# A change to a kernel

A Trainium2 kernel in raw Bass for eight cores. Each change is traced through the code before it is run; then its result is given, and at the end why.

## The inputs

From the reference program:

~~~python
D_MODEL = 1024
BATCH = 8
SEQ = 4096
DEPTH = 1
CTX_LEN = 256
GRID_W = 64
EPS = 1e-6
CHUNK = 128
A_GROUPS = 8
A_WIDTH = 1024
A_GROUP_DIM = A_WIDTH // A_GROUPS
N_HEADS = 16
N_KV_HEADS = 4
HEAD_DIM = 64
B_WIDTH = N_HEADS * HEAD_DIM
KV_WIDTH = N_KV_HEADS * HEAD_DIM
WINDOW = 128
BLOCK = 128
ROPE_BASE = 10000.0
N_EXPERTS = 16
CAPACITY_FACTOR = 2
D_EXPERT = 2048
OFF_U = 0
OFF_VA = OFF_U + A_WIDTH
OFF_Q = OFF_VA + A_WIDTH
OFF_K = OFF_Q + B_WIDTH
OFF_VB = OFF_K + KV_WIDTH
OFF_GATE = OFF_VB + KV_WIDTH
IN_COLS = OFF_GATE + 2 * D_MODEL
def setup_inputs(seed: int = 0) -> dict:
    key = jax.random.key(seed)
    ks = jax.random.split(key, 24)
    f32 = jnp.float32
    D = D_MODEL
    def nrm(k, shape, s):
        return jax.random.normal(k, shape, f32) * s
    return {
        "x": nrm(ks[0], (BATCH, SEQ, D), 1.0),
        "c": nrm(ks[1], (BATCH, D), 1.0),
        "ctx": nrm(ks[2], (BATCH, CTX_LEN, D), 1.0),
        "c_ctx": nrm(ks[3], (D,), 1.0),
        "w_ada": nrm(ks[4], (DEPTH, D, 6 * D), 0.3 * D ** -0.5),
        "b_ada": nrm(ks[5], (DEPTH, 6 * D), 0.02),
        "norm1_g": 1.0 + nrm(ks[6], (DEPTH, D), 0.05),
        "w_in": nrm(ks[7], (DEPTH, D, IN_COLS), D ** -0.5),
        "b_merge_gate": nrm(ks[8], (DEPTH, 2 * D), 0.02),
        "gmlp_ln_g": 1.0 + nrm(ks[9], (DEPTH, A_WIDTH), 0.05),
        "gmlp_ln_b": nrm(ks[10], (DEPTH, A_WIDTH), 0.02),
        "w_spatial": nrm(ks[11], (DEPTH, A_GROUPS, CHUNK, CHUNK), CHUNK ** -0.5),
        "b_spatial": nrm(ks[12], (DEPTH, A_GROUPS, CHUNK), 0.02),
        "attn_sink": nrm(ks[13], (DEPTH, N_HEADS), 0.5),
        "w_proj_a": nrm(ks[14], (DEPTH, A_WIDTH, D), A_WIDTH ** -0.5),
        "w_proj_b": nrm(ks[15], (DEPTH, B_WIDTH, D), B_WIDTH ** -0.5),
        "w_out": nrm(ks[16], (DEPTH, D, D), D ** -0.5),
        "norm2_g": 1.0 + nrm(ks[17], (DEPTH, D), 0.05),
        "w_router": nrm(ks[18], (DEPTH, D, N_EXPERTS), D ** -0.5),
        "w_exp_gate": nrm(ks[19], (DEPTH, N_EXPERTS, D, D_EXPERT), D ** -0.5),
        "w_exp_up": nrm(ks[20], (DEPTH, N_EXPERTS, D, D_EXPERT), D ** -0.5),
        "w_exp_down": nrm(ks[21], (DEPTH, N_EXPERTS, D_EXPERT, D), D_EXPERT ** -0.5),
        "final_g": 1.0 + nrm(ks[22], (D,), 0.05),
    }
~~~

## The kernel

This version passes the check below. Parts that the changes do not touch are left out, as marked.

~~~python
import numpy as np
from contextlib import ExitStack
import concourse.bass as bass
import concourse.mybir as mybir
from concourse.bass_utils import run_bass_kernel_spmd
F32 = mybir.dt.float32
BF16 = mybir.dt.bfloat16
I32 = mybir.dt.int32
AF = mybir.ActivationFunctionType
ALU = mybir.AluOpType
AX = mybir.AxisListType
D = 1024
L = 4096
NT = 32
CTX = 256
NE = 16
CAP = 512
# ... lines 18 to 22 left out
        self.sem = sem
        self.n = 0
    def inc(self, inst):
        self.n += 1
        return inst.then_inc(self.sem, 1)
def _build():
    nc = bass.Bass("TRN2", target_bir_lowering=False)
    pe, act, dve, pool, sp = nc.tensor, nc.scalar, nc.vector, nc.gpsimd, nc.sync
    KIN = "ExternalInput"
    def din(name, shape, dt=F32):
        return nc.dram_tensor(name, list(shape), dt, kind=KIN).ap()
    x_d = din("x", [L, D])
    ctx_d = din("ctx", [CTX, D])
    cc_d = din("cc", [128, 8, 2])
    wada_d = din("w_ada", [D, 6 * D])
    badafp_d = din("bada_fp", [128, 16])
    badabc_d = din("bada_bc", [128, 4 * D])
    n1g_d = din("n1g_fp", [128, 8])
    n2g_d = din("n2g_bc", [128, D])
    fg_d = din("fg_bc", [128, D])
    lng_d = din("lng_bc", [128, D])
    lnb_d = din("lnb_bc", [128, D])
    bmg_d = din("bmg_bc", [128, 2 * D])
    wsT_d = din("wsT", [128, 8, 128])
    wsP_d = din("wsP", [128, 8, 128])
    bs_d = din("bs_pg", [128, 8])
    sink_d = din("sink_bc", [128, 16])
    wr_d = din("wr", [128, 8, NE])
    win_d = din("w_in", [D, 5632])
    wpa_d = din("w_proj_a", [D, D])
    wpb_d = din("w_proj_b", [D, D])
    wout_d = din("w_out", [D, D])
    weg_d = din("w_exp_gate", [NE, D, DE])
    weu_d = din("w_exp_up", [NE, D, DE])
    wed_d = din("w_exp_down", [NE, DE, D])
    cos_d = din("rope_cos", [128, NT, 2, 16])
    sin_d = din("rope_sin", [128, NT, 2, 16])
# ... lines 60 to 67 stand in the diff
    h2_d = nc.dram_tensor("h2_s", [L, D], BF16, kind="Internal").ap()
    aff_d = nc.dram_tensor("aff_s", [L, NE], F32, kind="Internal").ap()
    wg_s = nc.dram_tensor("wg_s", [NE, 4, 128, 8, 512], BF16, kind="Internal").ap()
    wu_s = nc.dram_tensor("wu_s", [NE, 4, 128, 8, 512], BF16, kind="Internal").ap()
    wd_s = nc.dram_tensor("wd_s", [NE, 128, 16, D], BF16, kind="Internal").ap()
    g1_s = nc.dram_tensor("g1_s", [128, D], F32, kind="Internal").ap()
    sem = nc.alloc_semaphore
    V = Own(sem("dve_own"))
    A = Own(sem("act_own"))
    def rows(t):
        return slice(t * 128, (t + 1) * 128)
    def half(h):
        return slice(h * 512, (h + 1) * 512)
    def join(engines, targets):
        for e in engines:
            for s, v in targets:
                e.wait_ge(s, v)
    def dve_rstd(st, ci, co, n=1, sc=8):
        v = st[:, sc:sc + n]
        ti = st[:, sc + n:sc + 2 * n].bitcast(I32)
        tt = st[:, sc + 2 * n:sc + 3 * n]
        y = st[:, co:co + n]
        V.inc(dve.tensor_scalar(out=v, in0=st[:, ci:ci + n], scalar1=1.0 / D, scalar2=EPS, op0=ALU.mult, op1=ALU.add))
        V.inc(dve.tensor_single_scalar(out=ti, in_=v.bitcast(I32), scalar=1, op=ALU.arith_shift_right)
              ._wait_ge(V.sem, V.n))
        V.inc(dve.tensor_scalar(out=y.bitcast(I32), in0=ti, scalar1=-1.0, scalar2=float(0x5f3759df), op0=ALU.mult,
                                op1=ALU.add)._wait_ge(V.sem, V.n))
        for _ in range(3):
            V.inc(dve.tensor_tensor(out=tt, in0=y, in1=y, op=ALU.mult)._wait_ge(V.sem, V.n))
            V.inc(dve.tensor_tensor(out=tt, in0=tt, in1=v, op=ALU.mult)._wait_ge(V.sem, V.n))
            V.inc(dve.tensor_scalar(out=tt, in0=tt, scalar1=-0.5, scalar2=1.5, op0=ALU.mult, op1=ALU.add)
                  ._wait_ge(V.sem, V.n))
            V.inc(dve.tensor_tensor(out=y, in0=y, in1=tt, op=ALU.mult)._wait_ge(V.sem, V.n))
# ... lines 101 to 112 left out
    def pool_cast_to(upto):
        while cast_n[0] < min(upto, 160):
            ex, j = divmod(cast_n[0], 10)
            if j < 8:
                u = j // 2
                src, dst = (wgv, wg_s) if j % 2 == 0 else (wuv, wu_s)
                i = pool.dma_start(out=dst[ex, u], in_=src[ex, :, :, u * 512:(u + 1) * 512])
            else:
                c = slice((j - 8) * 8, (j - 7) * 8)
# ... lines 122 to 124 left out
    with ExitStack() as top:
        uniq = [0]
        def sb(stack, name, shape, dt=F32):
            uniq[0] += 1
            return stack.enter_context(nc.sbuf_tensor("s%d_%s" % (uniq[0], name), list(shape), dt))
        ident_f = sb(top, "ident_f", [128, 128])
        ident_b = sb(top, "ident_b", [128, 128], BF16)
        A1 = sb(top, "A1", [128, 8, 2])
        B1 = sb(top, "B1", [128, 8, 2])
# ... lines 134 to 140 stand in the diff
        ps = [top.enter_context(nc.psum_tensor("ps%d" % i, [128, 512], F32)) for i in range(8)]
        def bank_b(i):
            return ps[i][:].bitcast(BF16)
        p1w = ExitStack()
        w1 = sb(p1w, "w1", [128, 8, 3072], BF16)
        wpa = sb(p1w, "wpa", [128, 8, D], BF16)
        wsT = sb(p1w, "wsT", [128, 8, 128], BF16)
        s_w1 = sem("w1_loaded")
        def pool_w1():
# ... lines 150 to 168 left out
        with ExitStack() as ph:
# ... lines 170 to 182 left out
            def stage0_sp():
                sp.dma_start(out=ident_f[:], in_=ident_d).then_inc(s_ident, 16)
                for dst, src in ((cc, cc_d), (bada_fp, badafp_d), (bada_bc, badabc_d), (n1g, n1g_d), (n2g, n2g_d)):
                    sp.dma_start(out=dst[:], in_=src).then_inc(s_c0, 16)
# ... lines 187 to 212 left out
            def stage0_dve():
# ... lines 214 to 218 left out
                for k in range(8):
                    dve.tensor_copy(out=sc_rep[:, k, :], in_=sc[:, k, 0:1].to_broadcast([128, 128])).then_inc(s_screp, 1)
# ... lines 221 to 232 left out
                V.inc(dve.tensor_tensor(out=A1[:], in0=A1[:], in1=n1g[:].unsqueeze(2).to_broadcast([128, 8, 2]),
                                        op=ALU.mult)._wait_ge(V.sem, V.n))
# ... lines 235 to 237 left out
                V.inc(dve.tensor_tensor(out=A2_bc[:], in0=A2_bc[:], in1=n2g[:], op=ALU.mult)._wait_ge(V.sem, V.n))
# ... lines 239 to 252 left out
        with ExitStack() as ph:
# ... lines 254 to 277 left out
            def stage1_sp():
                join([sp], end0)
                for dst, src in ((wsP, wsP_d), (bs, bs_d), (lng, lng_d), (lnb, lnb_d), (bga, bmg_d[:, 0:D])):
                    sp.dma_start(out=dst[:], in_=src).then_inc(s_c1, 16)
# ... lines 282 to 290 left out
            def act_square(t):
# ... lines 292 to 294 left out
                act.activation(out=xhats[t % 2][:], in_=xts[t % 3][:], func=AF.Square,
                               accum_out=sm[t % 3][:, 0:1]).then_inc(s_psq, 1)
            def act_T(t, g):
# ... lines 298 to 300 left out
                for j in range(4):
                    k = 4 * g + j
                    i = act.activation(out=hTs[t % 2][:, k, :], in_=ps[g][:, j * 128:(j + 1) * 128], func=AF.Identity,
                                       bias=B1[:, k, 0:1], scale=A1[:, k, 0:1])
                i.then_inc(s_aact, 1)
            def act_v(t, h):
# ... lines 307 to 309 left out
                act.activation(out=vs[:, half(h)], in_=ps[2 + h][:], func=AF.Gelu_apprx_tanh,
                               accum_out=sm[t % 3][:, 2 + h:3 + h]).then_inc(s_aact, 1)
            def act_vsq(t):
                act.wait_ge(s_adve, 3 * t + 1)
                act.wait_ge(s_aact, 9 * t + 4)
                act.activation(out=junk[:], in_=vs[:], func=AF.Square, bias=sm[t % 3][:, 4:5],
                               accum_out=sm[t % 3][:, 5:6]).then_inc(s_aact, 1)
# ... lines 317 to 321 left out
            def act_ga(t, h):
                act.wait_ge(s_adve, 3 * t + 2 + h)
                act.activation(out=gas[t % 3][:, half(h)], in_=gas[t % 3][:, half(h)], func=AF.Tanh,
                               scale=0.5).then_inc(s_aact, 1)
            def act_yaT(t, g):
# ... lines 327 to 329 left out
                act.activation(out=yaT[:, 4 * g:4 * g + 4, :].rearrange("p a b -> p (a b)"), in_=bank_b(6 + g)[:, 0:512],
                               func=AF.Copy).then_inc(s_cact, 1)
# ... lines 332 to 428 left out
            def dve_pro(t):
                st = sm[t % 3]
# ... lines 431 to 433 left out
                dve.tensor_scalar(out=xhats[t % 2][:], in0=xts[t % 3][:], scalar1=st[:, 1:2], scalar2=None,
                                  op0=ALU.mult).then_inc(s_px, 1)
            def dve_ln(t):
                st = sm[t % 3]
# ... lines 438 to 440 left out
                dve.tensor_scalar(out=st[:, 4:5], in0=st[:, 4:5], scalar1=-1.0 / D, scalar2=None,
                                  op0=ALU.mult).then_inc(s_adve, 1)
# ... lines 443 to 450 left out
            def dve_mix(t, h):
# ... lines 452 to 454 left out
                dve.tensor_tensor(out=t1[:, half(h)], in0=ps[4 + h][:], in1=lng[:, half(h)], op=ALU.mult).then_inc(s_bdve, 1)
# ... lines 456 to 459 left out
                dve.tensor_tensor(out=yas[t % 2][:, half(h)], in0=t1[:, half(h)], in1=us[t % 2][:, half(h)],
                                  op=ALU.mult).then_inc(s_bdve, 1)
            def dve_ma(t, h):
# ... lines 463 to 466 left out
                dve.scalar_tensor_tensor(out=mas[t % 2][:, half(h)], in0=gas[t % 3][:, half(h)], scalar=1.0,
                                         in1=ps[6 + h][:], op0=ALU.add, op1=ALU.mult).then_inc(s_cdve, 1)
            def dve_ga(t, h):
# ... lines 470 to 472 left out
                dve.tensor_tensor(out=gas[t % 3][:, half(h)], in0=ps[2 + h][:], in1=bga[:, half(h)],
                                  op=ALU.add).then_inc(s_adve, 1)
# ... lines 475 to 533 left out
        s_3pe, s_3act, s_3dve = sem("rt_pe"), sem("rt_act"), sem("rt_dve")
# ... lines 535 to 537 left out
        NC_ = 2
        with ExitStack() as ph:
# ... lines 540 to 573 left out
            lg = sb(ph, "lg", [128, NE])
            lg2 = sb(ph, "lg2", [128, NE])
# ... lines 576 to 596 left out
            def sp_x2(n):
# ... lines 598 to 602 left out
                src = ctx_d[rows(n), :] if n < NC_ else x_d[rows(n - NC_), :]
# ... lines 604 to 638 left out
            def take(which, banks, s, v):
# ... lines 640 to 814 left out
            def act_sq2(n):
# ... lines 816 to 818 left out
                act.activation(out=xhats[n % 2][:], in_=xts[n % 2][:], func=AF.Square,
                               accum_out=smA[n % 3][:, 0:1]).then_inc(s_2sq, 1)
            def act_T2(n, g):
# ... lines 822 to 831 left out
                for j in range(4):
                    k = 4 * g + j
                    i = act.activation(out=hT[:, k, :], in_=ps[qb(n, g)][:, j * 128:(j + 1) * 128], func=AF.Identity,
                                       bias=B1[:, k, col:col + 1], scale=A1[:, k, col:col + 1])
                i.then_inc(s_qact, 1)
            def act_q(t, h):
# ... lines 838 to 841 left out
                act.activation(out=qsb[:, half(h)], in_=ps[qb(n, 2 + h)][:], func=AF.Copy).then_inc(s_qact, 1)
            def act_kv(n):
# ... lines 844 to 857 left out
                act.activation(out=qsb[:, 1024:1280], in_=KV[:, 0:256], func=AF.Copy).then_inc(s_qact, 1)
                act.activation(out=Vd[:, :, 0:64], in_=KV[:, 256:512].rearrange("p (h d) -> p h d", h=4),
                               func=AF.Copy).then_inc(s_qact, 1)
            def act_KT(n):
# ... lines 862 to 866 left out
                act.activation(out=KT[:].rearrange("p a b -> p (a b)"), in_=bank_b(qb(n, 3 if ctx else 5))[0:64, 0:512],
                               func=AF.Copy).then_inc(s_qact, 1)
            def act_QT(t, h4):
# ... lines 870 to 873 left out
                act.activation(out=QTs[t % 3][:, h4 * 4:h4 * 4 + 4, :].rearrange("p a b -> p (a b)"),
                               in_=bank_b(qb(n, 6 + h4))[0:64, 0:512], func=AF.Copy).then_inc(s_qact, 1)
# ... lines 876 to 881 left out
            def act_exp(t, kvh, i):
# ... lines 883 to 885 left out
                act.activation(out=PTs[(kvh % 2) * 5 + i][:], in_=ps[s_bank(t, use_qk(t, kvh, i))][:], func=AF.Exp,
                               scale=0.125).then_inc(s_exp, 1)
            def act_ybT(t, g):
# ... lines 889 to 892 left out
                act.activation(out=ybTs[t % 2][:, 4 * g:4 * g + 4, :].rearrange("p a b -> p (a b)"),
                               in_=bank_b(s_bank(t, 4 * nk + 4 + g))[:, 0:512], func=AF.Copy).then_inc(s_tya, 1)
            def act_gb(t, h):
                act.wait_ge(s_2dve, 8 * t + 1 + h)
                act.activation(out=gb[:, half(h)], in_=gb[:, half(h)], func=AF.Tanh, scale=0.5).then_inc(s_2act, 1)
            def act_mgT(t, g):
# ... lines 899 to 901 left out
                act.activation(out=mgT[:, 4 * g:4 * g + 4, :].rearrange("p a b -> p (a b)"), in_=bank_b(6 + g)[:, 0:512],
                               func=AF.Copy).then_inc(s_2act, 1)
            def act_x1sq(t):
# ... lines 905 to 908 left out
                act.activation(out=h2fs[t % 2][:], in_=xres[:], func=AF.Square,
                               accum_out=smBs[t % 2][:, 2:3]).then_inc(s_2act, 1)
            def act_h2T(t, g):
# ... lines 912 to 914 left out
                act.activation(out=h2T[:, 4 * g:4 * g + 4, :].rearrange("p a b -> p (a b)"), in_=ps[7][:],
                               func=AF.Copy).then_inc(s_3act, 1)
            def act_rexp(t):
                act.wait_ge(s_3dve, 3 * t + 1)
                act.activation(out=lg[:], in_=ps[7][:, 0:NE], func=AF.Exp, bias=smBs[t % 2][:, 4:5],
                               accum_out=smBs[t % 2][:, 5:6]).then_inc(s_3act, 1)
# ... lines 921 to 972 left out
            def dve_pro2(n):
                st = smA[n % 3]
# ... lines 975 to 977 left out
                dve.tensor_scalar(out=xhats[n % 2][:], in0=xts[n % 2][:], scalar1=st[:, 1:2], scalar2=None,
                                  op0=ALU.mult).then_inc(s_2px, 1)
# ... lines 980 to 987 left out
            def dve_rope(t, j):
# ... lines 989 to 995 left out
                dve.tensor_tensor(out=tv[0], in0=x1, in1=cb, op=ALU.mult).then_inc(s_rdve, 1)
# ... lines 997 to 1000 left out
                dve.tensor_tensor(out=d1, in0=tv[0], in1=tv[1], op=ALU.subtract).then_inc(s_rdve, 1)
                dve.tensor_tensor(out=tv[3], in0=x2, in1=cb, op=ALU.mult).then_inc(s_rdve, 1)
                dve.wait_ge(s_rdve, base + 3)
                dve.wait_ge(s_rpool, pb + 2)
                dve.tensor_tensor(out=d2, in0=tv[2], in1=tv[3], op=ALU.add).then_inc(s_rdve, 1)
            def dve_QT(t, h4):
# ... lines 1007 to 1010 left out
                dve.tensor_copy(out=QTs[t % 3][:, h4 * 4:h4 * 4 + 4, :].rearrange("p a b -> p (a b)"),
                                in_=bank_b(qb(n, 6 + h4))[0:64, 0:512]).then_inc(s_qdve, 1)
            def dve_mask(t, kvh, i):
                mi = keys(t)[i][2]
                if mi is not None:
                    pt = PTs[(kvh % 2) * 5 + i]
                    dve.wait_ge(s_exp, sc_at(t, kvh, i))
                    dve.tensor_tensor(out=pt[:], in0=pt[:], in1=mask[:, mi, :], op=ALU.mult).then_inc(s_msk, 1)
            def dve_yb(t, kvh):
# ... lines 1020 to 1026 left out
                V.inc(dve.reciprocal(out=den[:, 4:8], in_=den[:, 0:4])._wait_ge(V.sem, V.n))
# ... lines 1028 to 1030 left out
                dve.tensor_tensor(out=yb[:, kvh * 256:(kvh + 1) * 256].rearrange("p (r d) -> p r d", r=4),
                                  in0=ov[:, :, 0:64], in1=den[:, 4:8].unsqueeze(2).to_broadcast([128, 4, 64]),
                                  op=ALU.mult).then_inc(s_yb, 1)
            def dve_gb(t, h):
# ... lines 1035 to 1037 left out
                dve.tensor_tensor(out=gb[:, half(h)], in0=ps[6][:], in1=bgb[:, half(h)], op=ALU.add).then_inc(s_2dve, 1)
            def dve_mg(t, h):
# ... lines 1040 to 1043 left out
                dve.scalar_tensor_tensor(out=h2fs[t % 2][:, half(h)], in0=gb[:, half(h)], scalar=1.0, in1=ps[6 + h][:],
                                         op0=ALU.add, op1=ALU.mult).then_inc(s_2dve, 1)
            def dve_x1(t, h):
                dve.wait_ge(s_2pe, 8 * t + 7 + h)
                dve.wait_ge(s_xres, 16 * (t + 1))
                dve.tensor_tensor(out=xres[:, half(h)], in0=ps[6 + h][:], in1=xres[:, half(h)],
                                  op=ALU.add).then_inc(s_2dve, 1)
            def dve_h2(t):
                st = smBs[t % 2]
                dve.wait_ge(s_2act, 5 * t + 5)
                dve_rstd(st, 2, 3)
                dve.wait_ge(V.sem, V.n)
                dve.scalar_tensor_tensor(out=h2fs[t % 2][:], in0=xres[:], scalar=st[:, 3:4], in1=A2_bc[:], op0=ALU.mult,
                                         op1=ALU.mult).then_inc(s_2dve, 1)
                dve.wait_ge(s_2dve, 8 * t + 7)
                dve.tensor_tensor(out=h2fs[t % 2][:], in0=h2fs[t % 2][:], in1=B2_bc[:], op=ALU.add).then_inc(s_2dve, 1)
            def dve_route(t):
                st = smBs[t % 2]
                dve.wait_ge(s_3pe, 3 * t + 3)
                V.inc(dve.tensor_reduce(out=st[:, 4:5], in_=ps[7][:, 0:NE], axis=AX.X, op=ALU.max))
                dve.wait_ge(V.sem, V.n)
                dve.tensor_scalar(out=st[:, 4:5], in0=st[:, 4:5], scalar1=-1.0, scalar2=None,
                                  op0=ALU.mult).then_inc(s_3dve, 1)
# ... lines 1067 to 1078 stand in the diff
                        11: (3, 0), 12: (3, 1), 13: (3, 2)}
                if r in plan:
                    kvh, p = plan[r]
                    for i in ((0, 1), (2, 3), (4,))[p]:
                        if i < nk:
                            dve_mask(t, kvh, i)
                elif r in (6, 10, 14, 15):
                    dve_yb(t, (6, 10, 14, 15).index(r))
            def stage2_dve():
                join([dve], end1)
                for k in range(8):
# ... lines 1090 to 1092 left out
                    dve.scalar_tensor_tensor(out=wo[:, k, :], in0=xts[k % 2][:], scalar=0.5, in1=g1_bc[:], op0=ALU.mult,
                                             op1=ALU.mult).then_inc(s_wo, 1)
# ... lines 1095 to 1132 left out
            def pool_rope(t, j):
# ... lines 1134 to 1138 left out
                pool.tensor_tensor(out=tv[1], in0=x2, in1=sn, op=ALU.mult).then_inc(s_rpool, 1)
                pool.tensor_tensor(out=tv[2], in0=x1, in1=sn, op=ALU.mult).then_inc(s_rpool, 1)
            def pool_mg(t, h):
# ... lines 1142 to 1145 left out
                pool.tensor_tensor(out=mgb[:, half(h)], in0=h2fs[t % 2][:, half(h)], in1=mat[:, half(h)],
                                   op=ALU.add).then_inc(s_2pool, 1)
# ... lines 1148 to 1152 left out
            def stage2_pool():
                join([pool], end1)
# ... lines 1155 to 1170 left out
                        pool_rope(i, 2)
                    if 0 <= i - 3 < NT:
                        pool_h2b(i - 3)
                pool_cast_to(160)
            stage2_sp()
            stage2_pe()
            stage2_act()
            stage2_dve()
            stage2_pool()
# ... lines 1180 to 1314 stand in the diff
        s_xe = [sem("xe%d_gathered" % i) for i in range(2)]
        s_ag = [sem("affg%d_gathered" % i) for i in range(3)]
        s_xt_pe, s_xt_act, s_xt_dve = sem("xeT_pe"), sem("xeT_act"), sem("xeT_dve")
        s_gu, s_silu2, s_prod = sem("gate_up_pe"), sem("silu_done"), sem("prod_done")
        s_dn, s_ysc, s_yg2 = sem("down_pe"), sem("y_scaled"), sem("y_gated")
        s_ysb = [sem("ysb%d_scattered" % i) for i in range(4)]
        with ExitStack() as ph:
            wgu = [sb(ph, "wgu%d" % i, [128, 2, 8, 512], BF16) for i in range(4)]
            wd = [sb(ph, "wd%d" % i, [128, 16, D], BF16) for i in range(2)]
# ... lines 1324 to 1335 left out
            def sp_wd(ex):
                if ex >= 2:
                    sp.wait_ge(s_dn, 8 * (ex - 1))
                for hh in range(2):
                    c = slice(hh * 8, (hh + 1) * 8)
                    sp.dma_start(out=wd[ex % 2][:, c, :], in_=wd_s[ex][:, c, :]).then_inc(s_wd[ex % 2], 16)
            def stage4_sp():
                join([sp], end3)
# ... lines 1344 to 1365 left out
            def pool_scatter(ex):
# ... lines 1367 to 1369 left out
                for c in range(4):
                    pool.wait_ge(s_yg2, 8 * ex + 2 * c + 2)
                    ix = bass.IndirectOffsetOnAxis(ap=idx_i[:, ex, c:c + 1], axis=0)
                    pool.indirect_dma_start(out=acc_d, out_offset=ix, in_=ysb[c][:], in_offset=None,
                                            compute_op=ALU.add).then_inc(s_ysb[c], 16)
# ... lines 1375 to 1424 left out
            def act_y(ex, c, h):
# ... lines 1426 to 1430 left out
                act.activation(out=ysb[c][:, half(h)], in_=ps[2 * c + h][:], func=AF.Copy,
                               scale=affg[ex % 3][c][:, ex:ex + 1]).then_inc(s_ysc, 1)
            def stage4_act():
                join([act], end3)
                for ex in range(NE):
                    for k in (0, 2, 4, 6):
                        act.wait_ge(s_xt_pe, 8 * ex + k + 1)
                        act.activation(out=xeT[:, k, :], in_=bank_b(k)[:, 0:512], func=AF.Copy).then_inc(s_xt_act, 1)
# ... lines 1439 to 1446 left out
            def stage4_dve():
                join([dve], end3)
                for ex in range(NE):
                    for k in (1, 3, 5, 7):
                        dve.wait_ge(s_xt_pe, 8 * ex + k + 1)
                        dve.tensor_copy(out=xeT[:, k, :], in_=bank_b(k)[:, 0:512]).then_inc(s_xt_dve, 1)
                    for fc in range(16):
                        dve.wait_ge(s_gu, 32 * ex + 2 * fc + 2)
                        dve.wait_ge(s_silu2, 16 * ex + fc + 1)
                        dve.tensor_tensor(out=hTm[:, fc, :], in0=ps[(2 * fc + 1) % 8][:], in1=sg[fc % 2][:],
                                          op=ALU.mult).then_inc(s_prod, 1)
                    for c in range(4):
                        for h in range(2):
                            dve.wait_ge(s_ysc, 8 * ex + 2 * c + h + 1)
                            dve.tensor_tensor(out=ysb[c][:, half(h)], in0=ysb[c][:, half(h)], in1=g2_bc[:, half(h)],
                                              op=ALU.mult).then_inc(s_yg2, 1)
# ... lines 1463 to 1472 left out
        with ExitStack() as ph:
# ... lines 1474 to 1493 left out
            def stage5_act():
                join([act], end4)
                for t in range(NT):
# ... lines 1497 to 1502 left out
                    act.activation(out=junk[:], in_=xin[t % (2 * G)][:], func=AF.Square,
                                   accum_out=sm[g % 2][:, j:j + 1]).then_inc(s_5sq, 1)
            def stage5_dve():
                join([dve], end4)
                dve.wait_ge(s_fg, 16)
                for g in range(NT // G):
# ... lines 1509 to 1511 left out
                    for j in range(G):
# ... lines 1513 to 1515 left out
                        dve.scalar_tensor_tensor(out=xo[t % (2 * G)][:], in0=xin[t % (2 * G)][:],
                                                 scalar=sm[g % 2][:, G + j:G + j + 1], in1=fg[:], op0=ALU.mult,
                                                 op1=ALU.mult).then_inc(s_5out, 1)
# ... lines 1519 to 1523 left out
def _consts():
    c = {}
    tok = np.arange(128)[:, None] + 128 * np.arange(NT)[None, :]
    row = (tok // 64).astype(np.float64)
    col = (tok % 64).astype(np.float64)
    fr = 10000.0 ** (-np.arange(0, 32, 2, dtype=np.float64) / 32)
    ang = np.stack([row[..., None] * fr, col[..., None] * fr], axis=2)
    c["rope_cos"] = np.cos(ang).astype(np.float32)
    c["rope_sin"] = np.sin(ang).astype(np.float32)
    j = np.arange(128)[:, None]
    i = np.arange(128)[None, :]
    m0 = (j >= i).astype(np.float32)
    m1 = (j <= i).astype(np.float32)
# ... lines 1537 to 1544 stand in the diff
    bc = lambda v: np.ascontiguousarray(np.broadcast_to(np.asarray(v, np.float32)[None, :], (128, v.shape[-1])))
    fp = lambda v: np.ascontiguousarray(np.asarray(v, np.float32).reshape(-1, 128).T)
    shared = {}
    b_ada = np.asarray(inp["b_ada"], np.float32)[0]
    shared["w_ada"] = f(inp["w_ada"][0])
    shared["bada_fp"] = fp(b_ada[:2 * D])
    shared["bada_bc"] = bc(b_ada[2 * D:])
    shared["n1g_fp"] = fp(np.asarray(inp["norm1_g"])[0])
    shared["n2g_bc"] = bc(np.asarray(inp["norm2_g"])[0])
    shared["fg_bc"] = bc(np.asarray(inp["final_g"]))
# ... lines 1555 to 1557 left out
    ws = np.asarray(inp["w_spatial"], np.float32)[0]
    shared["wsT"] = np.ascontiguousarray(ws.transpose(2, 0, 1))
    shared["wsP"] = np.ascontiguousarray(ws.transpose(1, 0, 2))
    shared["bs_pg"] = np.ascontiguousarray(np.asarray(inp["b_spatial"], np.float32)[0].T)
    shared["sink_bc"] = bc(np.asarray(inp["attn_sink"])[0])
    wr = np.asarray(inp["w_router"], np.float32)[0]
# ... lines 1564 to 1572 left out
    x = np.asarray(inp["x"], np.float32)
    c = np.asarray(inp["c"], np.float32)
# ... lines 1575 to 1592 left out
~~~

## The check

Each version is built for the chip and then run in the instruction-level simulator with its race detector on. The run must end, and the outputs must be finite and agree with the reference within bounds. A version can fail by a data race, a semaphore race, a deadlock, NaN or inf, wrong values, a read of memory that it has not written, or a refusal by the build. The simulator fills memory that was never written with NaN and refuses most reads of bytes that still belong to an earlier tile.

## Change 1, to the kernel above

~~~diff
--- before.py
+++ after.py
@@ -60,8 +60,12 @@
     mask_d = din("masks", [128, 2, 512])
     ident_d = din("ident", [128, 128])
     iota_d = din("iota", [128, 128])
-    pidx_d = din("pidx", [128, 1])
-    tri_d = din("tri", [128, 128])
+    tri_d = din("tri_incl", [128, 128])
+    trit_d = din("tri_tiles", [32, 128])
+    bones_d = din("block_ones", [128, 128])
+    bbelow_d = din("block_below", [128, 128])
+    c128_d = din("c128", [128, 1])
+    rc_d = din("rank_of", [128, 5])
     y_d = nc.dram_tensor("y", [L, D], F32, kind="ExternalOutput").ap()
     ma_d = nc.dram_tensor("ma_s", [L, D], F32, kind="Internal").ap()
     acc_d = nc.dram_tensor("acc_s", [L, D], F32, kind="Internal").ap()
@@ -134,7 +138,7 @@
         A2_bc = sb(top, "A2_bc", [128, D])
         B2_bc = sb(top, "B2_bc", [128, D])
         g2_bc = sb(top, "g2_bc", [128, D])
-        aff_all = sb(top, "aff_all", [128, NT, NE])
+        aff_all = sb(top, "aff_all", [128, 4, 8, NE])
         idx_i = sb(top, "idx_i", [128, NE, 4], I32)
         ones_f = sb(top, "ones_f", [128, 128])
         ones_b = sb(top, "ones_b", [128, 128], BF16)
@@ -1067,12 +1071,12 @@
                 dve.wait_ge(s_3act, 3 * t + 3)
                 V.inc(dve.reciprocal(out=st[:, 6:7], in_=st[:, 5:6]))
                 dve.wait_ge(V.sem, V.n)
-                dve.tensor_scalar(out=aff_all[:, t, :], in0=lg[:], scalar1=st[:, 6:7], scalar2=None,
+                dve.tensor_scalar(out=aff_all[:, t % 4, t // 4, :], in0=lg[:], scalar1=st[:, 6:7], scalar2=None,
                                   op0=ALU.mult).then_inc(s_3dve, 1)
                 dve.wait_ge(s_3dve, 3 * t + 2)
                 if t >= 1:
                     dve.wait_ge(s_aff, 16 * t)
-                dve.tensor_copy(out=lg2[:], in_=aff_all[:, t, :]).then_inc(s_3dve, 1)
+                dve.tensor_copy(out=lg2[:], in_=aff_all[:, t % 4, t // 4, :]).then_inc(s_3dve, 1)
             def dve_attn(t, r):
                 nk = nkeys(t)
                 plan = {0: (0, 0), 1: (0, 1), 2: (0, 2), 3: (1, 0), 4: (1, 1), 5: (1, 2), 7: (2, 0), 8: (2, 1), 9: (2, 2),
@@ -1180,135 +1184,212 @@
             end2 = [(s_3pe, 3 * NT), (s_2pe, 8 * NT), (s_3act, 3 * NT), (s_tya, 2 * NT), (s_3dve, 3 * NT), (s_2pool, 3 * NT),
                     (s_acc, 16 * NT), (s_h2, 16 * NT), (s_aff, 16 * NT)]
         s_c3 = sem("stage3_consts")
-        s_cnt = sem("count_matmul")
-        s_cs = sem("count_scan")
-        s_pos = sem("position_matmul")
-        s_posr = sem("position_read")
-        s_onehot = sem("onehot_ready")
-        s_ixpe = sem("index_matmul")
-        s_ixadd = sem("index_added")
+        s_tpe, s_tact, s_tdve = sem("affT_pe"), sem("affT_act"), sem("affT_dve")
+        s_cand, s_cnt, s_lo = sem("candidate_counted"), sem("count_matmul"), sem("search_step")
+        s_need = sem("need_matmul")
+        s_sel = sem("chosen_ready")
+        s_spe, s_rep_d, s_rep_a = sem("chosenT_pe"), sem("rep_dve"), sem("rep_act")
+        s_tot, s_totsb, s_ex, s_g = sem("totals_pe"), sem("totals_read"), sem("before_pe"), sem("indicator_ready")
+        s_cs, s_csa, s_csd = sem("ranks_pe"), sem("ranks_act"), sem("ranks_dve")
+        s_o, s_oread_a, s_oread_d, s_tt = sem("rows_pe"), sem("rows_act"), sem("rows_dve"), sem("tile_no_pe")
         s_idx = sem("index_ready")
         with ExitStack() as ph:
-            lo = sb(ph, "lo", [128, NE])
-            mid = sb(ph, "mid", [128, NE])
-            cmp_ = sb(ph, "cmp", [128, NT, NE])
-            cnt = sb(ph, "cnt", [128, NE])
-            pred = sb(ph, "pred", [128, NE])
-            tq = sb(ph, "tq", [128, NE])
-            selb = sb(ph, "selb", [128, NT, NE], BF16)
-            csf = sb(ph, "csf", [128, NT, NE])
-            csb = sb(ph, "csb", [128, NT, NE], BF16)
+            bones = sb(ph, "bones", [128, 128])
+            bbelow = sb(ph, "bbelow", [128, 128])
             tri_f = sb(ph, "tri_f", [128, 128])
             tri_b = sb(ph, "tri_b", [128, 128], BF16)
+            ntri_b = sb(ph, "ntri_b", [128, 128], BF16)
+            trit_f = sb(ph, "trit_f", [32, 128])
+            trit_b = sb(ph, "trit_b", [32, 128], BF16)
             iota = sb(ph, "iota", [128, 128])
-            pidx = sb(ph, "pidx", [128, 1])
-            pos = sb(ph, "pos", [128, NT, NE])
-            posi = sb(ph, "posi", [128, NT, NE], I32)
-            clo_i = sb(ph, "clo_i", [128, NT, NE], I32)
-            chi_i = sb(ph, "chi_i", [128, NT, NE], I32)
-            clo = sb(ph, "clo", [128, NT, NE])
-            chi = sb(ph, "chi", [128, NT, NE])
-            As = [sb(ph, "A%d" % i, [128, NE, 128], BF16) for i in range(3)]
-            Bs = [sb(ph, "B%d" % i, [128, NE, 4], BF16) for i in range(2)]
-            Rs = [sb(ph, "R%d" % i, [128, NE, 8], BF16) for i in range(2)]
-            idxs = sb(ph, "idxs", [128, NE, 8])
+            c128 = sb(ph, "c128", [128, 1])
+            rc = sb(ph, "rc", [128, 5])
+            affT = sb(ph, "affT", [128, 512])
+            ones512 = sb(ph, "ones512", [128, 512], BF16)
+            hit = sb(ph, "hit", [128, 512], BF16)
+            gt = sb(ph, "gt", [128, 512], BF16)
+            eq = sb(ph, "eq", [128, 512], BF16)
+            eqcs = sb(ph, "eqcs", [128, 512])
+            take = sb(ph, "take", [128, 512], BF16)
+            chosen = sb(ph, "chosen", [128, 512], BF16)
+            lo = sb(ph, "lo", [128, 1])
+            cand = sb(ph, "cand", [128, 1])
+            cnt = sb(ph, "cnt", [128, 1])
+            tq = sb(ph, "tq", [128, 1])
+            cgt = sb(ph, "cgt", [128, 1])
+            need = sb(ph, "need", [128, 1])
+            rep = sb(ph, "rep", [128, NE, 4, 32], BF16)
+            prv = sb(ph, "prv", [128, NE, 4, 32], BF16)
+            tot = sb(ph, "tot", [32, NE], BF16)
+            thr = sb(ph, "thr", [128, NE])
+            ind = sb(ph, "ind", [128, NE, 128], BF16)
+            rank = sb(ph, "rank", [128, NE, 128], BF16)
+            junk_a = sb(ph, "junk_a", [128, 512], BF16)
+            junk_d = sb(ph, "junk_d", [128, 3, 512], BF16)
+            below = sb(ph, "below", [128, NE, 4])
+            tno = sb(ph, "tno", [128, NE, 4])
             idxf = sb(ph, "idxf", [128, NE, 4])
-            fl = "p t e -> p (t e)"
-            def ix_view(t):
-                return ps[2 + t % 4][:, 0:NE * 8].rearrange("p (e c) -> p e c", e=NE)
-            def stage3_sp():
-                join([sp], end2)
-                for dst, src in ((tri_f, tri_d), (iota, iota_d), (pidx, pidx_d)):
-                    sp.dma_start(out=dst[:], in_=src).then_inc(s_c3, 16)
+            def stage3_act_loads():
+                join([act], end2)
+                for dst, src in ((bones, bones_d), (bbelow, bbelow_d), (tri_f, tri_d), (trit_f, trit_d), (iota, iota_d),
+                                 (c128, c128_d), (rc, rc_d)):
+                    act.dma_start(out=dst[:], in_=src).then_inc(s_c3, 16)
             def stage3_pe():
                 join([pe], end2)
+                for j in range(4):
+                    i = pe.transpose(ps[0][:, j * 128:(j + 1) * 128], aff_all[:, j].rearrange("p b e -> p (b e)"), ident_f[:])
+                i.then_inc(s_tpe, 1)
+                pe.wait_ge(s_c3, 112)
                 for it in range(NBIS):
-                    pe.wait_ge(V.sem, cnt_at[it])
-                    pe.matmul(ps[it % 2][:, 0:NE], ones_f[:], cnt[:], start=True, stop=True).then_inc(s_cnt, 1)
-                pe.wait_ge(s_cs, 1)
-                pe.matmul(ps[0][:], tri_b[:], selb[:].rearrange(fl), start=True, stop=False)
-                pe.matmul(ps[0][:], ones_b[:], csb[:].rearrange(fl), start=False, stop=True).then_inc(s_pos, 1)
-                for t in range(NT):
-                    pe.wait_ge(s_onehot, t + 1)
-                    if t >= 4:
-                        pe.wait_ge(s_ixadd, t - 3)
+                    pe.wait_ge(s_cand, it + 1)
+                    pe.matmul(ps[1][:, 0:1], bones[:], cnt[:], start=True, stop=True).then_inc(s_cnt, 1)
+                pe.wait_ge(V.sem, cgt_at[0])
+                pe.matmul(ps[1][:, 0:1], bones[:], cgt[:], start=True, stop=False)
+                pe.wait_ge(V.sem, eqcs_at[0])
+                pe.matmul(ps[1][:, 0:1], bbelow[:], eqcs[:, 511:512], start=False, stop=True).then_inc(s_need, 1)
+                pe.wait_ge(s_sel, 1)
+                for j in range(4):
+                    i = pe.transpose(bank_b(0)[:, j * 128:(j + 1) * 128], chosen[:, j * 128:(j + 1) * 128], ident_b[:])
+                i.then_inc(s_spe, 1)
+                pe.wait_ge(s_rep_d, 1)
+                for ex in range(NE):
+                    i = pe.matmul(ps[2][0:32, ex:ex + 1], rep[:, ex, 0, :], ones_b[:, 0:1], start=True, stop=True)
+                i.then_inc(s_tot, 1)
+                pe.wait_ge(s_rep_a, 1)
+                pe.wait_ge(s_rep_d, 2)
+                for g in range(4):
+                    for ex in range(4 * g, 4 * g + 4):
+                        o = ps[4 + g][:, (ex % 4) * 128:(ex % 4 + 1) * 128]
+                        pe.matmul(o, rep[:, ex].rearrange("p c t -> p (c t)"), tri_b[:], start=True, stop=False)
+                        i = pe.matmul(o, prv[:, ex].rearrange("p c t -> p (c t)"), ntri_b[:], start=False, stop=True)
+                    i.then_inc(s_cs, 1)
+                    if g == 0:
+                        pe.wait_ge(s_totsb, 1)
+                        pe.matmul(ps[2][:, 256:256 + NE], trit_b[:], tot[:], start=True, stop=True).then_inc(s_ex, 1)
+                pe.wait_ge(s_g, 1)
+                for c in range(4):
                     for ex in range(NE):
-                        i = pe.matmul(ix_view(t)[:, ex, :], As[t % 3][:, ex, :], Rs[t % 2][:, ex, :], start=True, stop=True)
-                    i.then_inc(s_ixpe, 1)
-            cnt_at = []
-            def dve_bisect(it):
-                V.inc(dve.tensor_scalar(out=mid[:], in0=lo[:], scalar1=2.0 ** (-(it + 1)), scalar2=None, op0=ALU.add)
-                      ._wait_ge(V.sem, V.n))
-                V.inc(dve.tensor_tensor(out=cmp_[:], in0=aff_all[:], in1=mid[:].unsqueeze(1).to_broadcast([128, NT, NE]),
-                                        op=ALU.is_ge)._wait_ge(V.sem, V.n))
-                V.inc(dve.tensor_reduce(out=cnt[:], in_=cmp_[:].rearrange("p t e -> p e t"), axis=AX.X, op=ALU.add)
-                      ._wait_ge(V.sem, V.n))
-                cnt_at.append(V.n)
+                        i = pe.matmul(ps[c][:, ex:ex + 1], ind[32 * c:32 * c + 32, ex, :],
+                                      ones_b[32 * c:32 * c + 32, 0:1], start=True, stop=True, tile_position=(32 * c, 0))
+                i.then_inc(s_tt, 1)
+                pe.wait_ge(s_csa, 2)
+                pe.wait_ge(s_csd, 2)
+                for n in range(16):
+                    g, c = n // 4, n % 4
+                    if n >= 4:
+                        pe.wait_ge(*rows_read(n - 4))
+                    for ex in range(4 * g, 4 * g + 4):
+                        i = pe.matmul(ps[4 + n % 4][:, (ex % 4) * 128:(ex % 4 + 1) * 128], ind[32 * c:32 * c + 32, ex, :],
+                                      rank[32 * c:32 * c + 32, ex, :], start=True, stop=True, tile_position=(32 * c, 0))
+                    i.then_inc(s_o, 1)
+            def rows_read(n):
+                return (s_oread_a, n // 4 + 1) if n % 4 == 3 else (s_oread_d, 3 * (n // 4) + n % 4 + 1)
+            cgt_at, eqcs_at = [], []
+            def dve_search(it):
+                V.inc(dve.tensor_single_scalar(out=cand[:].bitcast(I32), in_=lo[:].bitcast(I32), scalar=1 << (29 - it),
+                                               op=ALU.bitwise_or)._wait_ge(V.sem, V.n))
+                dve.wait_ge(V.sem, V.n)
+                dve.tensor_scalar(out=hit[:], in0=affT[:], scalar1=cand[:, 0:1], scalar2=None, op0=ALU.is_ge, op1=ALU.add,
+                                  accum_out=cnt[:]).then_inc(s_cand, 1)
                 dve.wait_ge(s_cnt, it + 1)
-                V.inc(dve.tensor_scalar(out=pred[:], in0=ps[it % 2][:, 0:NE], scalar1=float(CAP) - 0.5, scalar2=None,
-                                        op0=ALU.is_ge))
-                V.inc(dve.tensor_tensor(out=tq[:], in0=mid[:], in1=pred[:], op=ALU.mult)._wait_ge(V.sem, V.n))
+                V.inc(dve.scalar_tensor_tensor(out=tq[:], in0=ps[1][:, 0:1], scalar=float(CAP) - 0.5, in1=cand[:],
+                                               op0=ALU.is_ge, op1=ALU.mult))
                 V.inc(dve.tensor_tensor(out=lo[:], in0=lo[:], in1=tq[:], op=ALU.max)._wait_ge(V.sem, V.n))
-            def dve_positions():
-                V.inc(dve.tensor_tensor(out=cmp_[:], in0=aff_all[:], in1=lo[:].unsqueeze(1).to_broadcast([128, NT, NE]),
-                                        op=ALU.is_ge)._wait_ge(V.sem, V.n))
-                V.inc(dve.tensor_copy(out=selb[:], in_=cmp_[:])._wait_ge(V.sem, V.n))
-                V.inc(dve.memset(csf[:, 0, :], 0.0))
-                for t in range(1, NT):
-                    V.inc(dve.tensor_tensor(out=csf[:, t, :], in0=csf[:, t - 1, :], in1=cmp_[:, t - 1, :], op=ALU.add)
-                          ._wait_ge(V.sem, V.n))
-                dve.wait_ge(V.sem, V.n)
-                dve.tensor_copy(out=csb[:], in_=csf[:]).then_inc(s_cs, 1)
-                dve.wait_ge(s_pos, 1)
-                V.inc(dve.tensor_scalar(out=cmp_[:], in0=cmp_[:], scalar1=-8192.0, scalar2=8192.0, op0=ALU.mult, op1=ALU.add))
-                V.inc(dve.tensor_tensor(out=pos[:].rearrange(fl), in0=ps[0][:], in1=cmp_[:].rearrange(fl), op=ALU.add)
-                      ._wait_ge(V.sem, V.n))
-                V.inc(dve.tensor_copy(out=posi[:], in_=pos[:])._wait_ge(V.sem, V.n))
-                V.inc(dve.tensor_single_scalar(out=clo_i[:], in_=posi[:], scalar=7, op=ALU.arith_shift_right)
-                      ._wait_ge(V.sem, V.n))
-                V.inc(dve.tensor_single_scalar(out=chi_i[:], in_=posi[:], scalar=127, op=ALU.bitwise_and))
-                dve.wait_ge(V.sem, V.n)
-                V.inc(dve.tensor_copy(out=clo[:], in_=clo_i[:]))
-                V.inc(dve.tensor_copy(out=chi[:], in_=chi_i[:]))
-            def dve_onehot(t):
-                if t >= 3:
-                    dve.wait_ge(s_ixpe, t - 2)
-                V.inc(dve.tensor_tensor(out=As[t % 3][:], in0=chi[:, t, :].unsqueeze(2).to_broadcast([128, NE, 128]),
-                                        in1=iota[:].unsqueeze(1).to_broadcast([128, NE, 128]), op=ALU.is_equal))
-                V.inc(dve.tensor_tensor(out=Bs[t % 2][:], in0=clo[:, t, :].unsqueeze(2).to_broadcast([128, NE, 4]),
-                                        in1=iota[:, 0:4].unsqueeze(1).to_broadcast([128, NE, 4]), op=ALU.is_equal))
-                dve.wait_ge(V.sem, V.n)
-                if t >= 2:
-                    dve.wait_ge(s_ixpe, t - 1)
-                V.inc(dve.tensor_scalar(out=Rs[t % 2][:, :, 0:4], in0=Bs[t % 2][:], scalar1=float(t), scalar2=None,
-                                        op0=ALU.mult))
-                dve.wait_ge(V.sem, V.n)
-                dve.tensor_scalar(out=Rs[t % 2][:, :, 4:8], in0=Bs[t % 2][:], scalar1=pidx[:, 0:1], scalar2=None,
-                                  op0=ALU.mult).then_inc(s_onehot, 1)
-                dve.wait_ge(s_ixpe, t + 1)
-                if t >= 1:
-                    dve.wait_ge(s_ixadd, t)
-                dve.tensor_tensor(out=idxs[:], in0=ix_view(t), in1=idxs[:], op=ALU.add).then_inc(s_ixadd, 1)
+            def dve_choose():
+                dve.wait_ge(V.sem, V.n)
+                V.inc(dve.tensor_scalar(out=gt[:], in0=affT[:], scalar1=lo[:, 0:1], scalar2=None, op0=ALU.is_gt, op1=ALU.add,
+                                        accum_out=cgt[:]))
+                cgt_at.append(V.n)
+                V.inc(dve.tensor_scalar(out=eq[:], in0=affT[:], scalar1=lo[:, 0:1], scalar2=None, op0=ALU.is_equal))
+                dve.wait_ge(V.sem, V.n)
+                V.inc(dve.tensor_tensor_scan(out=eqcs[:], data0=ones512[:], data1=eq[:], initial=0.0, op0=ALU.mult,
+                                             op1=ALU.add))
+                eqcs_at.append(V.n)
+                dve.wait_ge(s_need, 1)
+                V.inc(dve.tensor_scalar(out=need[:], in0=ps[1][:, 0:1], scalar1=-1.0, scalar2=float(CAP), op0=ALU.mult,
+                                        op1=ALU.add))
+                dve.wait_ge(V.sem, V.n)
+                V.inc(dve.scalar_tensor_tensor(out=take[:], in0=eqcs[:], scalar=need[:, 0:1], in1=eq[:], op0=ALU.is_le,
+                                               op1=ALU.mult))
+                dve.wait_ge(V.sem, V.n)
+                dve.tensor_tensor(out=chosen[:], in0=take[:], in1=gt[:], op=ALU.add).then_inc(s_sel, 1)
+            def chosen_T(c):
+                return bank_b(0)[:, 0:512].rearrange("p (j b e) -> p e b j", j=4, b=8, e=NE)
+            def rep_view(t_, c):
+                return t_[:, :, c, :].rearrange("p e (b j) -> p e b j", b=8, j=4)
             def stage3_dve():
                 join([dve], end2)
-                dve.wait_ge(s_c3, 48)
+                V.inc(dve.memset(lo[:], 0.0))
+                V.inc(dve.memset(ones512[:], 1.0))
+                V.inc(dve.memset(prv[:, :, :, 0], 0.0))
+                dve.wait_ge(s_tpe, 1)
+                dve.tensor_copy(out=affT[:], in_=ps[0][:]).then_inc(s_tdve, 1)
+                dve.wait_ge(s_c3, 112)
                 V.inc(dve.tensor_copy(out=tri_b[:], in_=tri_f[:]))
-                V.inc(dve.memset(lo[:], 0.0))
+                V.inc(dve.tensor_scalar(out=ntri_b[:], in0=tri_f[:], scalar1=-1.0, scalar2=1.0, op0=ALU.mult, op1=ALU.add))
+                V.inc(dve.tensor_copy(out=trit_b[:], in_=trit_f[:]))
+                dve.wait_ge(s_tdve, 1)
                 for it in range(NBIS):
-                    dve_bisect(it)
-                dve_positions()
-                V.inc(dve.memset(idxs[:], 0.0))
-                dve.wait_ge(V.sem, V.n)
-                for t in range(NT):
-                    dve_onehot(t)
-                dve.wait_ge(s_ixadd, NT)
-                V.inc(dve.scalar_tensor_tensor(out=idxf[:], in0=idxs[:, :, 0:4], scalar=128.0, in1=idxs[:, :, 4:8],
-                                               op0=ALU.mult, op1=ALU.add))
+                    dve_search(it)
+                dve_choose()
+                dve.wait_ge(s_spe, 1)
+                dve.tensor_copy(out=rep_view(rep, 0), in_=chosen_T(0)).then_inc(s_rep_d, 1)
+                dve.wait_ge(s_tot, 1)
+                dve.tensor_copy(out=tot[:], in_=ps[2][0:32, 0:NE]).then_inc(s_totsb, 1)
+                dve.wait_ge(V.sem, V.n)
+                dve.tensor_copy(out=prv[:, :, :, 1:32], in_=rep[:, :, 0, 0:31].unsqueeze(2).to_broadcast([128, NE, 4, 31])
+                                )._wait_ge(s_rep_d, 1).then_inc(s_rep_d, 1)
+                dve.wait_ge(s_ex, 1)
+                V.inc(dve.tensor_scalar(out=thr[:], in0=ps[2][:, 256:256 + NE], scalar1=c128[:, 0:1], scalar2=None,
+                                        op0=ALU.subtract))
+                dve.wait_ge(V.sem, V.n)
+                dve.tensor_tensor(out=ind[:], in0=iota[:].unsqueeze(1).to_broadcast([128, NE, 128]),
+                                  in1=thr[:].unsqueeze(2).to_broadcast([128, NE, 128]), op=ALU.is_ge).then_inc(s_g, 1)
+                for g in (1, 3):
+                    dve.wait_ge(s_cs, g + 1)
+                    dve.tensor_copy(out=rank[:, 4 * g:4 * g + 4, :].rearrange("p e t -> p (e t)"),
+                                    in_=ps[4 + g][:]).then_inc(s_csd, 1)
+                for n in range(16):
+                    g, c = n // 4, n % 4
+                    if c == 3:
+                        continue
+                    dve.wait_ge(s_o, n + 1)
+                    for ex in range(4 * g, 4 * g + 4):
+                        w = slice((ex % 4) * 128, (ex % 4 + 1) * 128)
+                        i = dve.tensor_scalar(out=junk_d[:, c, w], in0=ps[4 + n % 4][:, w], scalar1=rc[:, c:c + 1],
+                                              scalar2=None, op0=ALU.is_le, op1=ALU.add, accum_out=below[:, ex, c:c + 1])
+                    i.then_inc(s_oread_d, 1)
+                dve.wait_ge(s_oread_a, 4)
+                V.inc(dve.tensor_scalar(out=below[:, :, 3], in0=below[:, :, 3], scalar1=0.5, scalar2=64.0, op0=ALU.mult,
+                                        op1=ALU.add))
+                dve.wait_ge(s_tt, 1)
+                for c in range(4):
+                    V.inc(dve.tensor_scalar(out=tno[:, :, c], in0=ps[c][:, 0:NE], scalar1=128.0, scalar2=-128.0, op0=ALU.mult,
+                                            op1=ALU.add))
+                dve.wait_ge(s_oread_d, 12)
+                dve.wait_ge(V.sem, V.n)
+                V.inc(dve.tensor_tensor(out=idxf[:], in0=tno[:], in1=below[:], op=ALU.add))
                 dve.wait_ge(V.sem, V.n)
                 dve.tensor_copy(out=idx_i[:], in_=idxf[:]).then_inc(s_idx, 1)
-            stage3_sp()
+            def stage3_act():
+                act.wait_ge(s_rep_d, 1)
+                act.activation(out=rep[:, :, 1:4, :], in_=rep[:, :, 0, :].unsqueeze(2).to_broadcast([128, NE, 3, 32]),
+                               func=AF.Copy).then_inc(s_rep_a, 1)
+                for g in (0, 2):
+                    act.wait_ge(s_cs, g + 1)
+                    act.activation(out=rank[:, 4 * g:4 * g + 4, :].rearrange("p e t -> p (e t)"), in_=ps[4 + g][:],
+                                   func=AF.Copy).then_inc(s_csa, 1)
+                for g in range(4):
+                    act.wait_ge(s_o, 4 * g + 4)
+                    for ex in range(4 * g, 4 * g + 4):
+                        w = slice((ex % 4) * 128, (ex % 4 + 1) * 128)
+                        i = act.activation(out=junk_a[:, w], in_=ps[7][:, w], func=AF.Sign, scale=-1.0, bias=rc[:, 4:5],
+                                           accum_out=below[:, ex, 3:4])
+                    i.then_inc(s_oread_a, 1)
+            stage3_act_loads()
             stage3_dve()
             stage3_pe()
+            stage3_act()
             end3 = [(s_idx, 1), (s_acc, 16 * NT), (s_h2, 16 * NT), (s_aff, 16 * NT)]
         s_wgu = [sem("wgu%d_loaded" % i) for i in range(4)]
         s_wd = [sem("wd%d_loaded" % i) for i in range(2)]
@@ -1537,8 +1618,14 @@
     c["masks"] = np.stack([np.tile(m0, (1, 4)), np.tile(m1, (1, 4))], axis=1).astype(np.float32)
     c["ident"] = np.eye(128, dtype=np.float32)
     c["iota"] = np.tile(np.arange(128, dtype=np.float32)[None, :], (128, 1))
-    c["pidx"] = np.arange(128, dtype=np.float32)[:, None].copy()
-    c["tri"] = (j < i).astype(np.float32)
+    c["tri_incl"] = (j <= i).astype(np.float32)
+    p = np.arange(128)
+    c["tri_tiles"] = (np.arange(32)[:, None] < (p % 32)[None, :]).astype(np.float32)
+    same = (p[:, None] % NE) == (p[None, :] % NE)
+    c["block_ones"] = same.astype(np.float32)
+    c["block_below"] = (same & (p[:, None] // NE < p[None, :] // NE)).astype(np.float32)
+    c["c128"] = (128.0 * (p // 32))[:, None].astype(np.float32)
+    c["rank_of"] = np.stack([p, p + 128, p + 256, p + 384, p + 384.5], axis=1).astype(np.float32)
     return c
 def _prep_inputs(inp):
     f = lambda a: np.ascontiguousarray(np.asarray(a, dtype=np.float32))
~~~

### Trace

1. The hunks in order.
   - Inputs: `pidx` and `tri` go; `tri_incl`, `tri_tiles` [32,128], `block_ones`, `block_below`, `c128` [128,1] and `rank_of` [128,5] come in.
   - `aff_all` becomes [128,4,8,NE].
   - `dve_route` writes and reads it at `[t % 4, t // 4]`.
   - Stage 3 is replaced: semaphores, tiles, ACT loads, and PE, DVE and ACT programs over `ps[0]` to `ps[7]`, ending in `idx_i`.
   - `_consts` supplies the new arrays.

2. Names and bytes. The six new `din` names match the six new keys of `_consts` in name and shape. `ones_b`, `ident_b` and `ident_f` stay in the top scope; the lines that fill `ones_b` and `ident_b` are left out. `aff_all` keeps its size of 512 floats. The stage 3 tiles come to about 34 KiB per partition, against about 35 KiB removed, so no space sum is needed. `take` rebinds the stage 2 function `take`, but the stage 2 programs are emitted before the rebinding. The left-out lines of stage 4 cannot be checked for a call to it. There are 24 semaphores in place of about 9. The total is left out, while the Trainium skill gives 256 per core.

3. Layout. `aff_all[:, j]` as (b e) is transposed, giving `affT[b*16+e, j*128+tok]` for tile t = 4b+j. One partition therefore holds 512 consecutive tokens, 512b to 512b+511, of expert e. `block_ones` joins partitions with equal p % 16, which is one expert. `block_below` selects smaller p // 16, which are earlier tokens. Both match.

4. Search. `lo` starts at 0 and `1 << (29 - it)` is OR-ed in. Trip 0 gives 0x20000000. With 30 trips the last bit is bit 0, and the largest pattern, 0x3fffffff, is below 2.0, so no candidate is NaN. Would `NBIS` above 30 shift by a negative count, or a small one leave low bits unsearched? Its line is left out and the diff does not touch it; nothing printed shows a bad value. The Trainium skill says an immediate in raw-bit mode is a raw pattern, so the OR is exact. `lo` becomes `max(lo, pred*cand)`, the ordinary greedy bit search.

5. Search ordering. `cand` waits on `V.n`, which covers `lo`; the count waits on `V.sem`. `accum_out=cnt[:]` is fp32 and increments `s_cand`; PE waits `it + 1`, writes `ps[1][:, 0:1]` and increments `s_cnt`; DVE waits `it + 1` and reads it. Trip 1 overwrites `cnt`, `hit` and `ps[1]` only after that wait, and the last trip is the same. `scalar2=None` with `op1=ALU.add` is read as the reduction operator of the accumulator; no printed line contradicts that.

6. Ties. `cgt_at[0]` and `eqcs_at[0]` are filled because `stage3_dve()` is emitted before `stage3_pe()`. The `cgt` matmul starts the group in `ps[1]`, and `bbelow` adds with `start=False`, with no other matmul to that bank between them, so the Trainium skill's `has_written` rule gives the sum. It waits on the last DVE read of `ps[1]` through `V.sem`. `need` = 512 minus all greater and earlier-block equals; `eqcs <= need` takes exactly the remainder. The scan computes 1*state + eq; `ones512` was covered by earlier `V.sem` waits. Exactly 512 are chosen when `lo` is the 512th value.

7. Transpose back. `chosen` and its output view are both bf16. `ps[0]` was last read by the `affT` copy, ordered by `s_tdve` and then `s_sel`. `"p (j b e) -> p e b j"` into (b j) puts tile 4b+j at slot t. Correct.

8. Copies. ACT fills `rep[:, :, 1:4, :]` after `s_rep_d` 1, while DVE fills `prv` from `rep[:, :, 0, 0:31]`; these bytes do not overlap. Slot 0 of `prv` is the memset. PE waits `s_rep_a` 1 and `s_rep_d` 2 before using either. `tri_b`, `ntri_b` and `trit_b` were waited by DVE through `V.sem` before those increments.

9. Do the rank matmuls give a wrong number by adding the previous tile? Row t, column i is count_t(≤ i) + count_{t-1}(> i). Summing over t = 0..T leaves all totals before T plus count_T(≤ i), the global inclusive rank. Each entry is at most 128 and exact in bf16; `tot` likewise. The suspicion ends as a telescoping sum.

10. Tile number. `thr` is before_t − 128c, so `ind` is 1 where before_t ≤ 128c + k. The column sum is T+1, and `128*x − 128` gives 128T. Banks `ps[0]` to `ps[3]`: the last reads of 0, 1 and 2 precede `s_rep_d` 1, `s_sel` and `s_g`, all waited; bank 3 has no stage 3 use before it, and PE joined `end2`.

11. Row tiles. The Trainium skill warns that different row tiles must not write one bank at the same time. Row tile c writes `ps[c]` in the first loop and `ps[4 + n % 4]` with c = n % 4 in the second, so in these two loops each bank sees one row tile. Positions 0/32/64/96 match the operands' start partitions, which that skill permits.

12. Reuse of banks 4 to 7. ACT reads ranks g = 0, 2 and DVE g = 1, 3; PE waits `s_csa` 2 and `s_csd` 2. At n = 4 PE waits `s_oread_d` ≥ 1; n = 7 waits `s_oread_a` ≥ 1; n = 14 waits `s_oread_d` 3*2+2+1 = 9, DVE's ninth group; n = 15 waits `s_oread_a` 3. All correct. Only the fourth instruction of a group increments, but the Trainium skill makes ACT and DVE queues strict FIFO. That alone is not completion order; each group uses separate columns of `junk` and `below`, and the same engine's serial datapath (DVE drains per op) leaves no visible gap.

13. Could PE, DVE and ACT wait in a ring? `s_rep_d` 1 → `s_tot` → `s_totsb` → `s_rep_d` 2; ACT gives `s_rep_a` from `s_rep_d` 1; PE gives `s_ex` after group 0, then groups 1 to 3 without waiting on DVE; DVE gives `s_g` and then waits `s_cs` 2 and 4. No ring.

14. Position within the tile. For c < 3, `is_le` against p + 128c counts tokens with inclusive rank ≤ r, the wanted index. For c = 3, Sign(p + 384.5 − rank) sums to 2n − 128, and `*0.5 + 64` gives n; the half keeps Sign off zero. ACT never waits `s_c3` for `rc`, but `s_rep_d` follows DVE's wait for 112 = 7*16. `below` and `tno` are waited through `s_oread_a` 4, `s_oread_d` 12 and `V.sem` before `idxf`.

15. Hand-over. `s_idx` follows all matmuls' reads, ACT's reads and the loads, so stage 4 may reuse the SBUF through `end3`. At entry ACT, PE and DVE each join `end2`.

16. No fault is found. The riskiest new access is PE's rewriting of banks 4 to 7 under ACT and DVE readers, closed by `pe.wait_ge(*rows_read(n - 4))` and the `s_csa`/`s_csd` waits. What stays open is the left-out `NBIS` and the builder's view of `accum_out` with `scalar2=None`. The forecast is a pass.

Verdict before the run: it passes the check (chance of passing: 81 in 100).

### Result

The version passed the check. It also gave the right result on a Trainium2 chip.

## Why change 1 passed

A near version failed with a data race:

~~~text
PsumBankConflict: PSUM bank conflict (core 0): PE WRITE(ps3) and the earlier PE WRITE(ps3) both use PSUM bank 3, partitions 0-31, and nothing orders them: the earlier instruction is PE instruction #10537 and engine PE is only synchronized with PE instructions through #10497. PSUM collision: two Tensor Engine matmuls from different row tiles (stationary operands at SBUF partitions 0 and 32, tiling mode 32x128) write the same PSUM bank quadrant (partitions 0-127 and 0-127) without ordering. The PE array runs different row tiles of one tiling mode concurrently; on trn2 this is NRT error 1004 (PSUM_COLLISION) at 4 or more fp32 columns per matmul and silently wrong sums at 1-2 columns.
[cut]
~~~

From that version to this one:

~~~diff
--- before.py
+++ after.py
@@ -1270,5 +1270,5 @@
                 for c in range(4):
                     for ex in range(NE):
-                        i = pe.matmul(ps[3][:, 4 * ex + c:4 * ex + c + 1], ind[32 * c:32 * c + 32, ex, :],
+                        i = pe.matmul(ps[c][:, ex:ex + 1], ind[32 * c:32 * c + 32, ex, :],
                                       ones_b[32 * c:32 * c + 32, 0:1], start=True, stop=True, tile_position=(32 * c, 0))
                 i.then_inc(s_tt, 1)
@@ -1364,6 +1364,7 @@
                                         op1=ALU.add))
                 dve.wait_ge(s_tt, 1)
-                V.inc(dve.tensor_scalar(out=tno[:].rearrange("p e c -> p (e c)"), in0=ps[3][:, 0:64], scalar1=128.0,
-                                        scalar2=-128.0, op0=ALU.mult, op1=ALU.add))
+                for c in range(4):
+                    V.inc(dve.tensor_scalar(out=tno[:, :, c], in0=ps[c][:, 0:NE], scalar1=128.0, scalar2=-128.0, op0=ALU.mult,
+                                            op1=ALU.add))
                 dve.wait_ge(s_oread_d, 12)
                 dve.wait_ge(V.sem, V.n)
~~~

The change brings in matmuls on 32-row slices, `ind[32 * c:32 * c + 32, ex, :]` with `tile_position=(32 * c, 0)`, so four row tiles of the PE array are in use and PE program order alone does not separate their writes. The easiest place to break is the tile-number loop, which runs c = 0 to 3 with no wait between the passes.

It holds because the output is `ps[c][:, ex:ex + 1]`: in this loop row tile c writes only bank c. Bank 2 also took the earlier 32-partition `trit_b` matmul, but `pe.wait_ge(s_g, 1)` orders that write before the loop. The near version wrote `ps[3][:, 4 * ex + c:4 * ex + c + 1]`, so all four row tiles wrote bank 3. Its message names PE writes to `ps3` from stationary operands at SBUF partitions 0 and 32, with nothing ordering them. Different columns did not help, since the conflict is per bank and quadrant. The PSUM page of the Trainium skill states the rule: different row tiles may not access the same bank at the same time, and software must keep them apart.

The DVE side follows: four reads of `ps[c][:, 0:NE]` into `tno[:, :, c]`. The later loop, `ps[4 + n % 4]` with c = n % 4, likewise keeps one row tile per bank.

The trace in hindsight. The forecast was right, and step 11 decided it: one row tile per bank in both loops, the point where the near version failed.

Step 12 is false in "leaves no visible gap": the Vector engine page says the DRAIN does not make a same-engine read-after-write safe. The order rests on the queues, which the Trainium skill calls strict FIFO, and on the increment on the last instruction of each group: `pe.wait_ge(*rows_read(n - 4))` guards the banks, and `dve.wait_ge(s_oread_a, 4)` and `dve.wait_ge(s_oread_d, 12)` guard `below`. The run with the race detector accepted it. Step 12 is also false in giving each group its own columns of `junk`: all four ACT groups rewrite `junk_a[:, w]`, and four DVE groups rewrite each `junk_d[:, c, w]`. That is harmless, because nothing reads them and the bank hand-over through PE orders the groups that share them.

Step 4 rested on the left-out `NBIS`, and step 5 guessed at `op1=ALU.add` with `scalar2=None`; the pass settles both for these inputs. Step 2's fill of `ones_b` and `ident_b` also lay in left-out lines. Step 2 also miscounts the space: the old stage's tiles come to about 33 KiB per partition, not 35, so the new stage is about 1 KiB larger; the accepted build settles that it fits.

To carry over. When a change introduces matmuls on 32-partition row slices, list the PSUM bank and quadrant that each row tile writes: different row tiles of one tiling mode need different banks or quadrants, or a wait or an explicit drain between them, even where their columns are disjoint.
